# A change to a kernel

A Trainium2 kernel in raw Bass. Each change is traced through the code before it is run; then its result is given, and at the end why.

## The inputs

From the reference program:

~~~python
D_MODEL = 1024
BATCH = 1
SEQ = 512
DEPTH = 2
N_MEM = 256
NORM_EPS = 1e-6
NEG_INF = -1e30
ATTN_BLOCK = 128
LRU_WIDTH = 1024
LRU_BLOCKS = 16
LRU_BLOCK_DIM = LRU_WIDTH // LRU_BLOCKS
CONV_WIDTH = 4
LRU_C = 8.0
LRU_A_MIN = 0.9
LRU_A_MAX = 0.999
DIL_GROUPS = ((128, 1), (512, 4), (2048, 16))
DIL_HEADS = 4
DIL_HEAD_DIM = 128
DIL_WIDTH = DIL_HEADS * DIL_HEAD_DIM
DIL_QKV = len(DIL_GROUPS) * DIL_WIDTH
MEM_HEADS = 4
MEM_HEAD_DIM = 64
MEM_WIDTH = MEM_HEADS * MEM_HEAD_DIM
NSA_HEADS = 16
NSA_KV_GROUPS = 2
NSA_HEADS_PER_GROUP = NSA_HEADS // NSA_KV_GROUPS
NSA_HEAD_DIM = 64
NSA_WIDTH = NSA_HEADS * NSA_HEAD_DIM
NSA_KV = NSA_KV_GROUPS * NSA_HEAD_DIM
CMP_BLOCK = 32
CMP_STRIDE = 16
SLC_BLOCK = 64
SLC_TOP_N = 8
WIN_SIZE = 512
PHI_HIDDEN = 256
SEL_FORCE = 1e6
N_EVEN = (DEPTH + 1) // 2
N_ODD = DEPTH // 2
HAWK_IN_SPLITS = (LRU_WIDTH, LRU_WIDTH, DIL_QKV, DIL_QKV, DIL_QKV, DIL_WIDTH, MEM_WIDTH, MEM_WIDTH)
HAWK_IN = sum(HAWK_IN_SPLITS)
MEM_LEN = 256
def setup_inputs(seed=0):
    out = dict(first_inputs(seed))
    for name, value in second_inputs(seed + 1).items():
        if name != "x":
            out[name + "_2"] = value
    return out
def setup_inputs(seed=0):
    import zlib
    import numpy as np
    out = dict(_drawn_inputs(seed))
    spreads = {}
    factors = {'hawk_norm': 5.693,
     'hawk_gate_a_b': 8.0,
     'hawk_gate_x_b': 8.0,
     'hawk_mem_norm': 8.0,
     'nsa_norm': 7.273,
     'nsa_pe_k': 8.0,
     'nsa_pe_v': 2.949,
     'nsa_mem_norm': 8.0,
     'mem_2': 3.609,
     'lambda_q1_2': 4.649,
     'lambda_k1_2': 4.924,
     'lambda_q2_2': 8.0,
     'lambda_k2_2': 6.804,
     'diff_subln_g_2': 38.924,
     'w_mem_kv_2': 3.529,
     'w_br_mem_2': 3.528,
     'router_bias_2': 6.895}
    for name, (base, spread) in spreads.items():
        noise = np.random.default_rng([zlib.crc32(name.encode()), seed]).standard_normal(out[name].shape)
        drawn = base * np.exp(spread * noise) if base else spread * noise
        out[name] = __import__('jax').numpy.asarray(drawn.astype(out[name].dtype))
    for name, factor in factors.items():
        out[name] = (out[name] * factor).astype(out[name].dtype)
    return out
~~~

## The kernel

This version passes the check below. Parts that the changes do not touch are left out, as marked.

~~~python
import itertools
from collections import namedtuple
from contextlib import ExitStack, contextmanager
import concourse.bass as bass
import numpy as np
from concourse import mybir
F32 = mybir.dt.float32
F32R = mybir.dt.float32r
I32 = mybir.dt.int32
ALU = mybir.AluOpType
ACT = mybir.ActivationFunctionType
AX_X = mybir.AxisListType.X
P = 128
BANK = 512
SEQ = 512
TT = SEQ // P
D = 1024
# ... lines 18 to 24 left out
DIL_GROUPS, DIL_HEADS, DIL_HD = 3, 4, 128
# ... lines 26 to 29 left out
NSA_HEADS, NSA_GROUPS, NSA_HD = 16, 2, 64
CMP_BLOCK, CMP_STRIDE = 32, 16
N_CMP = (SEQ - CMP_BLOCK) // CMP_STRIDE + 1
# ... lines 33 to 40 left out
MAX_BLOCKS = N_EXPERTS + MAX_OVER
# ... lines 42 to 52 left out
    ps = ident = columns = w_slots = col = fetched = n_fetched = early = n_early = expert_fetched = router_loaded = None
# ... lines 54 to 88 left out
def as_r(ap):
    t = ap.tensor
    if t.name not in rounded_views:
        nc, offset = places[t.name]
        rounded_views[t.name] = nc.alloc_sbuf_tensor_at(f"{t.name}_r", list(t.shape), F32R, offset=offset)
    return bass.AP(rounded_views[t.name], ap.offset, ap.ap)
# ... lines 95 to 99 left out
    pe.matmul(out, as_r(left[1]), as_r(right[0]), start=start, stop=False)
    pe.matmul(out, as_r(left[0]), as_r(right[1]), start=False, stop=False)
    return pe.matmul(out, as_r(left[0]), as_r(right[0]), start=False, stop=stop)
# ... lines 103 to 105 left out
def split(dve, hi, lo, rounded, at, done):
    dve.tensor_copy(as_r(hi), lo).then_inc(rounded, 1)
    dve.wait_ge(rounded, at)
    dve.tensor_tensor(as_r(lo), lo, as_r(hi).bitcast(F32), ALU.subtract).then_inc(done, 1)
# ... lines 110 to 116 left out
def start_first(sp, m, loads):
    for i, (dst, src) in enumerate(loads):
        sp.dma_start(dst, src).then_inc(m.early[i], 16)
    m.n_early += 1
def take_first(sp, m, loaded):
    for i in range(2):
        sp.wait_ge(m.early[i], 16 * m.n_early)
# ... lines 124 to 131 left out
def projection(nc, m, xT, jobs, ahead=False, early=False, beside=None, angles=None, rider=None):
    ps = m.ps
    Chunk = namedtuple("Chunk", "job c per tile low turn wn read")
    plan, tiles, lows, turns, weighted, read = [], 0, 0, 0, 0, 0
# ... lines 136 to 164 left out
        kind, col, w, first_col, toks_of = job["kind"], j * P, job["width"], 0, [j]
# ... lines 166 to 184 left out
    with stage(nc, "weights_loaded*4", "rounded", "weights_split*2", "first_loaded*2", "first_rounded", "first_split", "pair_read", "tile_ready", "tile_taken",
# ... lines 186 to 219 left out
        def _(dve):
# ... lines 221 to 244 left out
            def low_of_turned(raw, hi, scale, c, j, turn):
                dve.wait_ge(s.hi_taken, turn + j + 1)
                dve.scalar_tensor_tensor(out=as_r(raw[:, 4 * c + j, :]), in0=angles.turned[:, (turn + j) % 2, :], scalar=scale,
                                         in1=as_r(hi[:, 4 * c + j, :]).bitcast(F32), op0=ALU.mult, op1=ALU.subtract).then_inc(s.lo_taken, 1)
            def low_of_first():
                hi, lo = weight_part(m, 0)
                w = plan[0].job["width"]
                for k in range(4):
                    dve.wait_ge(s.first_rounded, k + 1)
                    dve.tensor_tensor(as_r(lo[:, k, 0:w]), lo[:, k, 0:w], as_r(hi[:, k, 0:w]).bitcast(F32),
                                      ALU.subtract).then_inc(s.first_split, 1)
# ... lines 256 to 324 left out
        def _(act):
# ... lines 326 to 332 left out
            for k in range(4):
# ... lines 334 to 336 left out
                act.activation(as_r(hi[:, k, 0:w]), lo[:, k, 0:w], ACT.Copy).then_inc(s.first_rounded, 1)
# ... lines 338 to 421 left out
def output_product(nc, m, yT, w, x, rescale=1.0, rider=None, norm=None):
# ... lines 423 to 426 left out
    with Tensors(nc) as sb, stage(nc, "weights_loaded*2", "first_loaded*2", "rounded", "y_rounded", "y_split", "first_rounded", "first_split",
                                  "weights_split", "read", "before_loaded", "before_scaled", "turned", "taken", *rider.names, *(NORM_SIGNALS if norm else ())) as (block, s):
        t_ = norm_tensors(sb) if norm else None
        before = t_.scratch[:, TT - 1, :] if norm else None
# ... lines 431 to 510 left out
        def _(act):
            w_hi, w_lo = weight_part(m, 0)
            for k in range(K):
                if k < steps[0][2]:
                    act.wait_ge(s.first_loaded[k // 2], 16)
                    act.activation(as_r(w_hi[:, k, :]), w_lo[:, k, :], ACT.Copy).then_inc(s.first_rounded, 1)
                act.activation(as_r(hi[:, k, :]), yT[k], ACT.Copy).then_inc(s.y_rounded, 1)
            if rider.act:
                rider.act(act, s)
            if norm:
                open_root(act, s, t_)
                if norm.before is not None:
                    act.wait_ge(s.before_loaded, 16)
                    act.activation(before, before, ACT.Copy, scale=rescale).then_inc(s.before_scaled, 1)
                else:
                    for t in range(TT):
                        act.activation(x[:, t, :], x[:, t, :], ACT.Copy, scale=rescale).then_inc(s.rescaled, 1)
                def take_columns(t):
                    for half in range(2):
                        act.wait_ge(s.turned, 2 * t + half + 1)
                        act.activation(norm.columns[:, 4 * half:4 * half + 4, t * P:(t + 1) * P], turned_half(t, half), ACT.Copy).then_inc(s.taken, 1)
# ... lines 532 to 539 left out
        def _(dve):
# ... lines 541 to 562 left out
            for q, (n, k0, ks) in enumerate(steps):
                w_hi, w_lo = weight_part(m, q % 2)
                for k in range(k0, k0 + ks) if n == 0 else ():
                    if q == 0:
                        dve.wait_ge(s.first_rounded, k + 1)
                        dve.tensor_tensor(as_r(w_lo[:, k, :]), w_lo[:, k, :], as_r(w_hi[:, k, :]).bitcast(F32), ALU.subtract).then_inc(s.first_split, 1)
                    dve.wait_ge(s.y_rounded, k + 1)
                    dve.tensor_tensor(as_r(yT[k]), yT[k], as_r(hi[:, k, :]).bitcast(F32), ALU.subtract).then_inc(s.y_split, 1)
# ... lines 571 to 590 left out
    return bag(pieces=running(len(u["pieces"]) for u in units),
               chunks=running(len(u["chunks"]) for u in units),
               dve_copies=running(sum(c["by"] == "dve" for c in u["chunks"]) for u in units),
               act_copies=running(sum(c["by"] == "act" for c in u["chunks"]) for u in units),
               products=running(u.get("products") is not None for u in units),
               closed=running(u["closes"] for u in units),
               scaled=running(len(u["pieces"]) if u["scales"] else 0 for u in units),
               mixed=running(len(u["pieces"]) if u["mixes"] else 0 for u in units))
def piece(mms, at, n, col, stat=0, parts=1, ready=None):
    return bag(mms=mms, at=at, n=n, col=col, stat=stat, parts=parts, ready=ready)
# ... lines 601 to 607 stand in the diff
    outs = [k for k, u in enumerate(units) if u.get("finish")]
    room = [flat(w[:, :, :]) for w in m.w_slots]
    width = 1280
    n_tables = tables["n"] if tables else 0
    quads = tables.get("build_quad") if tables else None
# ... lines 613 to 625 stand in the diff
        def e(k, p):
            return e_of[k % n_buf][:, p.col:p.col + p.n]
        def score_ap(p):
            return ps[:, p.at:p.at + p.n]
        def key_place(k, c):
            u = units[k]
            if u["kind"] == "cmp":
                return cmp_keys[:, u["quad"] % 2, :]
            return by_key[k % n_keys][:, c["dst"]:c["dst"] + c["n"]]
        def keys_left(k):
            old = k - n_keys
            if old < 0:
                return 0
            return cnt.products[old + (1 if units[old].get("products") is not None or not units[old]["chunks"] else 2)]
        def part(p, ap, i):
            size = p.n // p.parts
            return ap[:, i * size:(i + 1) * size]
# ... lines 643 to 648 stand in the diff
            elif units[old]["chunks"]:
                eng.wait_ge(s.turned, cnt.chunks[old + 1])
            else:
                eng.wait_ge(s.turned, cnt.chunks[old + 2])
# ... lines 653 to 656 left out
        def _(sp):
            for dst, src in loads:
                sp.dma_start(dst, src).then_inc(s.table_loaded, 16)
            for rows in zero_rows:
                sp.dma_start(rows.rearrange("(b p) d -> p b d", p=P),
                             zeros[:, :].unsqueeze(1).broadcast_to([P, MAX_BLOCKS, D])).then_inc(s.cleared, 16)
            if zero_rows:
                sp.wait_ge(s.cleared, 16 * len(zero_rows))
            if early:
                for place in (1, 2):
                    wait_left(sp, max(k for k in range(n_units) if k % n_buf == place))
                start_first(sp, m, early)
        @block.tensor
        def _(pe):
            def scores(k):
# ... lines 672 to 677 stand in the diff
                            mm = pe.matmul(out, left, right, start=i == 0, stop=i == len(mms) - 1)
                    mm.then_inc(s.scores_ready, 1)
            def turn(k):
                u = units[k]
# ... lines 682 to 692 left out
                for c in u["chunks"]:
                    for col, at in c["turns"]:
                        mm = pe.transpose(ps[:, at:at + P], held[:, col:col + P], m.ident[:, :])
                    mm.then_inc(s.turned, 1)
            def product(k):
# ... lines 698 to 708 left out
                if u.get("paired"):
                    products = u["products"](by_key[(k - 1) % n_keys], by_key[k % n_keys], cmp_keys)
                else:
                    products = [(slice(0, P), *p) for p in u["products"](by_key[k % n_keys], cmp_keys)]
                for n, (to, left, right, col, n_cols) in enumerate(products):
# ... lines 714 to 719 stand in the diff
                if k < len(idle):
                    idle_products(pe, m, idle[k])
                if 0 <= k - lag < n_units:
                    turn(k - lag)
                if 0 <= k - lag - 1:
                    product(k - lag - 1)
        @block.vector
        def _(dve):
# ... lines 728 to 733 left out
            def scan(k):
# ... lines 735 to 738 left out
                if u["kind"] == "cmp":
                    dve.wait_ge(s.scores_ready, cnt.pieces[k + 1])
                    dve.wait_ge(s.quad_tabled, u["quad"] + 1)
# ... lines 742 to 746 left out
                elif u["kind"] == "table":
                    if u.get("head") is not None:
                        dve.wait_ge(s.tabled, u["head"] + 1)
                    for n, p in enumerate(u["pieces"]):
                        dve.wait_ge(s.scores_ready, cnt.pieces[k] + p.ready)
                        dve.tensor_tensor_reduce(e(k, p), score_ap(p), u["tables"][n], -1.0, 3.0e38, ALU.add, ALU.min,
                                                 nt[:, p.stat:p.stat + 1]).then_inc(s.scanned, 1)
                else:
                    for n, p in enumerate(u["pieces"]):
                        dve.wait_ge(s.scores_ready, cnt.pieces[k] + n + 1)
                        dve.tensor_reduce(nt[:, p.stat:p.stat + p.parts], score_ap(p).rearrange("p (a n) -> p a n", a=p.parts), AX_X,
                                          ALU.max, negate=True).then_inc(s.scanned, 1)
                if mode == "joined" and u["closes"]:
# ... lines 760 to 762 left out
                    dve.tensor_tensor(spread[:, :, :], low_top[:, :].unsqueeze(1).broadcast_to([P, 3, TT]), tops,
                                      ALU.subtract).then_inc(s.spread_found, 1)
# ... lines 765 to 785 left out
                        link(dve.tensor_reduce(tot, e(k, u["pieces"][0]).rearrange("p (a n) -> p a n", n=32), AX_X, ALU.add))
# ... lines 787 to 821 left out
        def _(act):
            def exponent(k):
# ... lines 824 to 827 left out
                for n, p in enumerate(u["pieces"]):
                    act.wait_ge(s.scanned, cnt.pieces[k] + n + 1)
                    if u["kind"] == "cmp":
# ... lines 831 to 845 left out
            def copy(k):
                for n, c in enumerate(units[k]["chunks"]):
                    if c["by"] == "act":
                        act.wait_ge(s.turned, cnt.chunks[k] + n + 1)
                        if keys_left(k):
                            act.wait_ge(s.multiplied, keys_left(k))
                        act.activation(key_place(k, c), ps[:, c["at"]:c["at"] + c["n"]], ACT.Copy).then_inc(s.copied_act, 1)
            def finish(k):
# ... lines 854 to 859 stand in the diff
                if 0 <= k - lag < n_units:
                    copy(k - lag)
                if 0 <= k - lag - 1:
                    finish(k - lag - 1)
        @block.gpsimd
        def _(pool):
            def build(head):
                if head >= tables.get("n_rows", 2):
                    pool.wait_ge(s.scanned, tables["free"](head, cnt))
                tables["build"](pool, head).then_inc(s.tabled, 1)
            def build_quad(q):
                if q >= 2:
                    pool.wait_ge(s.scanned, tables["free_quad"](q, cnt))
                quads(pool, q).then_inc(s.quad_tabled, 1)
            def scale(k):
                u = units[k]
                w = wt[:, k % n_slots, :]
                for n, p in enumerate(u["pieces"]):
                    if u["kind"] == "cmp":
# ... lines 879 to 885 left out
            if loads:
                pool.wait_ge(s.table_loaded, 16 * len(loads))
# ... lines 888 to 922 left out
def stacked_scores(out, q, k):
    return [(out, [(as_r(q), as_r(k[:, 0, :])), (as_r(q), as_r(k[:, 1, :]))])]
def memory_columns(nc, m, heads, hd, score_mms, value_of, finish, early):
    per = P // hd
    units = []
# ... lines 928 to 956 left out
    units = []
# ... lines 958 to 971 left out
def memory_heads_64(nc, m, qms, kms, vm, yT, first, early):
    column_attention(nc, m, memory_pairs(m, qms, kms, vm, gated_by(yT, first), lambda h: 1024 * (h % 2), 2048), 2, 2, 3, 3, "alone",
                     early=early, n_keys=3)
def lru_rider(sb, m, a, xa, yT, steps):
# ... lines 976 to 983 left out
    def sync(sp, s):
        sp.wait_ge(s.zeroed, 2)
# ... lines 986 to 1036 left out
        return dict(kind="G", chunks=1, width=BANK, parts=range(4), ready=ready, product=product, before=before, take=take)
# ... lines 1038 to 1067 left out
    def pool(eng, s):
        for blk in blocks:
            eng.memset(blk[:, :, :], 0.0).then_inc(s.zeroed, 1)
# ... lines 1071 to 1088 left out
        def job(name, chunks, width, kind, take, skip=0):
# ... lines 1090 to 1137 left out
def normed_columns(nc, m, x, gain, xT, mem, mem_gain, memT, rows, pieces, blank=(), start=None):
    mem_rows, mem_normed = [flat(w[:, 0:4, :]).rearrange("p (t d) -> p t d", t=MT) for w in m.w_slots]
    with Tensors(nc) as sb, stage(nc, "x_loaded*4", "mem_loaded", "zeroed", "vectors_loaded", "vectors_turned", "columned", "opened",
# ... lines 1141 to 1150 left out
        def _(sp):
            if start:
                sp.dma_start(m.ident[:, :], start["ident"]).then_inc(s.vectors_loaded, 16)
# ... lines 1154 to 1156 left out
            if start:
                sp.wait_ge(s.zeroed, 1)
# ... lines 1159 to 1165 left out
        def _(pe):
            if start:
                pe.wait_ge(s.vectors_loaded, 16 * (len(placed) + 1))
                for g in range(2):
                    pe.transpose(m.ps[:, 7 * BANK + g * P:7 * BANK + (g + 1) * P], vectors[:, g, :], m.ident[:, :]).then_inc(s.vectors_turned, 1)
# ... lines 1171 to 1189 left out
        def _(act):
# ... lines 1191 to 1205 left out
            for k in range(2 * DK):
                if k == 2:
                    act.wait_ge(s.inverted, 2)
                    for t in range(MT):
                        act.activation(mem_normed[:, t, :], mem_rows[:, t, :], ACT.Copy, scale=inv[:, TT + t:TT + t + 1]).then_inc(s.mem_scaled, 1)
                act.wait_ge(s.turned, k + 1)
                to, g, n = (xT, gain, SEQ) if k < DK else (memT, mem_gain, N_MEM)
                act.activation(as_r(to.hi[:, k % DK, :]), bank(k, n), ACT.Copy, scale=g[:, k % DK:k % DK + 1]).then_inc(s.taken, 1)
        @block.vector
        def _(dve):
            dve.memset(opened[:, :], 1.0).then_inc(s.opened, 1)
            if start:
                dve.memset(vectors[:, :, :], 0.0).then_inc(s.zeroed, 1)
# ... lines 1219 to 1233 left out
            for k in range(2 * DK):
                dve.wait_ge(s.taken, k + 1)
                to, g, n = (xT, gain, SEQ) if k < DK else (memT, mem_gain, N_MEM)
                dve.scalar_tensor_tensor(out=as_r(to.lo[:, k % DK, :]), in0=bank(k, n), scalar=g[:, k % DK:k % DK + 1],
                                         in1=as_r(to.hi[:, k % DK, :]).bitcast(F32), op0=ALU.mult, op1=ALU.subtract).then_inc(s.split, 1)
# ... lines 1239 to 1252 left out
def dilated(nc, m, a, qT, kT, v, yT, spare, early):
    slopes = alibi_slopes(DIL_GROUPS * DIL_HEADS)
    with Tensors(nc) as sb:
# ... lines 1256 to 1264 left out
        units = []
# ... lines 1266 to 1286 left out
        tables = dict(n=DIL_HEADS, build=build, free=lambda h, cnt: cnt.pieces[DIL_GROUPS * (h - 1)])
        column_attention(nc, m, units, 1, 4, 5, 6, "joined", tables, idle=(8, 3, 3), early=early,
                         loads=[(dist[:, at[g]:at[g + 1]], a[name]) for g, name in enumerate(("dist_near", "dist_by4", "dist_by16"))])
# ... lines 1290 to 1299 left out
def compress(nc, m, a, kc, vc, k_cmp, v_cmp, gates, tables):
# ... lines 1301 to 1304 left out
    with Tensors(nc) as sb, stage(nc, "w1_loaded*8", "w2_loaded", "tables_loaded", "zeroed", "embedded", "sums_ready", "sums_taken", "turned",
# ... lines 1306 to 1309 left out
        off = sb("offset", [P, 4])
# ... lines 1311 to 1314 left out
        def _(sp):
# ... lines 1316 to 1319 left out
            sp.dma_start(tables.causal[:, :], a["dist_causal"]).then_inc(s.tables_loaded, 16)
            sp.dma_start(tables.cmp_tab[:, :, :], a["dist_cmp"]).then_inc(s.tables_loaded, 16)
# ... lines 1322 to 1328 left out
        def _(pe):
            def turn(i):
                pe.wait_ge(s.sums_taken, i + 1)
                for h in range(2):
                    n = 2 * i + h
                    pe.transpose(m.ps[:, (4 + n) * BANK:(4 + n) * BANK + rows], sums[0:rows, i, h * P:(h + 1) * P],
                                 m.ident[0:rows, 0:rows]).then_inc(s.turned, 1)
# ... lines 1336 to 1352 left out
            for g in range(NSA_GROUPS):
                for h in range(2):
                    mm = pe.matmul(m.ps[0:N_CMP, BANK + g * NSA_HD:BANK + (g + 1) * NSA_HD],
                                   hid[:, 2 + h, g * N_CMP:(g + 1) * N_CMP], w2[1][:, h, :], start=h == 0, stop=h == 1)
# ... lines 1357 to 1359 left out
        def _(pool):
            pool.memset(tables.zeros[:, :], 0.0)
        @block.vector
        def _(dve):
            for t in src:
                dve.memset(t[:, :, SEQ:], 0.0).then_inc(s.zeroed, 1)
# ... lines 1366 to 1372 stand in the diff
            dve.tensor_scalar(g, g, sees_any[:, 0:1], None, ALU.mult)
            for n in range(4):
                dve.wait_ge(s.turned, n + 1)
                at = (4 + n) * BANK + n_col - 1
                dve.tensor_copy(off[:, n:n + 1], m.ps[:, at:at + 1]).then_inc(s.offset, 1)
# ... lines 1378 to 1386 stand in the diff
                                    m.ps[0:N_CMP, BANK + g * NSA_HD:BANK + (g + 1) * NSA_HD]).then_inc(s.offset, 1)
            dve.wait_ge(s.offset, 9)
        @block.scalar
        def _(act):
            for i in range(2):
                act.wait_ge(s.sums_ready, i + 1)
                act.activation(sums[0:rows, i, :], m.ps[0:rows, (2 + i) * BANK:(2 + i) * BANK + PHI], ACT.Copy).then_inc(s.sums_taken, 1)
            for n in range(4):
                act.wait_ge(s.offset, n + 1)
                blocks = m.ps[:, (4 + n) * BANK:(4 + n) * BANK + NSA_GROUPS * per_group].rearrange("p (g n) -> p g n", n=per_group)
                act.activation(hid[:, n, :].rearrange("p (g n) -> p g n", n=N_CMP), blocks[:, :, 0:N_CMP], ACT.Silu,
                               bias=off[:, n:n + 1]).then_inc(s.hidden, 1)
            act.wait_ge(s.offset, 9)
            for g in range(NSA_GROUPS):
                for i in range(2, 4):
                    act.activation(v_cmp[32 * i:32 * i + N_CMP, g, i // 2, 64 * (i % 2):64 * (i % 2) + 64],
                                   m.ps[0:N_CMP, BANK + g * NSA_HD:BANK + (g + 1) * NSA_HD], ACT.Copy)
def stack_halves(dst, per, scale=1.0):
    def hi(act, bank, c, j):
        for h in range(2):
            n = 2 * (per * c + j) + h
            ins = act.activation(as_r(dst[0:64, n, :]), bank[64 * h:64 * h + 64, :], ACT.Copy, scale=scale)
        return ins
    def low(dve, bank, c, j):
        for h in range(2):
            n = 2 * (per * c + j) + h
            ins = dve.scalar_tensor_tensor(out=as_r(dst[64:128, n, :]), in0=bank[64 * h:64 * h + 64, :], scalar=scale,
                                           in1=as_r(dst[0:64, n, :]).bitcast(F32), op0=ALU.mult, op1=ALU.subtract)
        return ins
    return bag(hi=hi, low=low)
def twice_halves(dst, per=1):
    def hi(act, bank, c, j):
        for h in range(2):
            n = 2 * (per * c + j) + h
            for to in range(2):
                ins = act.activation(as_r(dst[64 * to:64 * to + 64, n, 0, :]), bank[64 * h:64 * h + 64, :], ACT.Copy)
# ... lines 1423 to 1441 left out
def nsa_layer(nc, m, a, x, moe):
# ... lines 1443 to 1445 left out
    with Tensors(nc) as sb:
        yT = sb("nsa_yT", [P, NSA_OUT // P, SEQ])
        with Tensors(nc) as sb1:
            qs = sb1("q_stack", [P, NSA_HEADS, SEQ])
            kc, vc = (sb1(n, [P, NSA_GROUPS, SEQ + CMP_BLOCK]) for n in ("kc", "vc"))
            ks, kw = (sb1(n, [P, NSA_GROUPS, 2, SEQ]) for n in ("ks", "kw"))
            vs, vw = (sb1(n, [P, TT, NSA_GROUPS, 192]) for n in ("vs", "vw"))
            gates = sb1("gates", [P, TT, 3 * NSA_HEADS])
            qms, kms, vm = memory_rooms(m)
            with Tensors(nc) as sb2:
# ... lines 1456 to 1458 left out
                normed_columns(nc, m, x, m.col["nsa_norm"], xT, a["mem"][0], m.col["nsa_mem_norm"], memT, rows_in(qs),
                               job_pieces(keys), [vs, vw, vm])
                mem_k, mem_v, mem_q = memory_jobs(qms, kms, vm, a["nsa_w_mem_kv"][0], memT, job("qm", 1, 256, "T", None))
                ks_, kw_, qs_ = twice_halves(ks), twice_halves(kw), stack_halves(qs, 4, NSA_HD ** -0.5)
                projection(nc, m, xT, [
                    dict(keys, take=take_part([take_halves(kc, 1), take_halves(vc, 1), no_index(ks_.hi), no_index(kw_.hi)]),
                         parts=[("T", i * P, P) for i in range(4)], low=[None, None, indexed(ks_.low), indexed(kw_.low)]),
                    dict(job("vs", 1, 2 * P + 3 * NSA_HEADS, "N", take_values(vs, vw, gates)),
                         spans=[(0, NSA_COLS["vs"], P), (P, NSA_COLS["vw"], P + 3 * NSA_HEADS)]),
                    mem_k,
                    dict(job("q", 2, 512, "T", qs_.hi), low=qs_.low),
                    mem_v,
                    job("z", 2, 512, "T", take_T(yT, ACT.Silu)),
# ... lines 1472 to 1478 stand in the diff
            nsa_attention(nc, m, a, qs, ks, kw, k_cmp, vs, vw, v_cmp, gates, yT, moe, tables,
                          memory_pairs(m, qms, kms, vm, gated_by(yT, 8), lambda h: 0, 1536),
                          first_loads(m, a["nsa_w_out"][0], pieces_of(NSA_OUT // P)[0][1]))
        with Tensors(nc) as sb1:
            output_product(nc, m, [yT[:, k, :] for k in range(NSA_OUT // P)], a["nsa_w_out"][0], x, rider=tables_rider(sb1, m, a))
def alibi_slopes(n):
    return [float(v) for v in np.exp2(-8.0 * np.arange(1, n + 1) / n).astype(np.float32)]
def nsa_attention(nc, m, a, qs, ks, kw, k_cmp, vs, vw, v_cmp, gates, yT, moe, tables, memory, early):
    causal, cmp_tab, zeros = tables
    with Tensors(nc) as sb:
        rows = sb("table_rows", [P, 4, SEQ])
        quads = sb("table_quads", [P, 2, TT, 4, 32])
# ... lines 1491 to 1502 stand in the diff
                    def products(even_keys, odd_keys, cmp_keys, h0=h0, b=b, v_=v_, g=g, q=q):
                        cmp = [] if b else [(slice(0, P), v_cmp[:, g, (h0 % 4) // 2, :], cmp_keys[:, q % 2, :], 0, SEQ)]
                        sides = [[(slice(64 * i, 64 * i + 64), *p) for p in causal_products(keys, lambda j: v_[:, j, g, 64:128])]
                                 for i, keys in enumerate((even_keys, odd_keys))]
                        return cmp + [p for both in zip(*sides) for p in both]
                    for h in (h0, h0 + 1):
                        unit_of[h, b] = len(units)
                        more = dict(products=products, paired=True, out=6 + (h // 2) % 2, first=b == 0,
                                    finish=(lambda dve, bank, n=h // 2: gated_by(yT)(dve, bank, n)) if b else None) if h > h0 else {}
                        units.append(unit(
                            "table", head=h, opens=b == 0, gate=gates[:, :, 3 * h + b + 1],
                            tables=causal_tables(rows[:, h % 4, :]),
# ... lines 1515 to 1521 stand in the diff
        def build_quad(pool, q):
            for n in range(4):
                ins = pool.tensor_scalar(quads[:, q % 2, :, n, :], cmp_tab[:, :, :], -slopes[4 * q + n], 1.0, ALU.mult, ALU.mult)
# ... lines 1525 to 1531 stand in the diff
    c2 = float(np.float32(np.round((2 * np.pi - c1) * 2 ** 21) / 2 ** 21))
    c3 = float(np.float32(2 * np.pi - c1 - c2))
    memT, minus_lam = m.late.memT, m.late.minus_lam
# ... lines 1535 to 1554 left out
    def turn(ks):
        def run(pe, s):
            pe.wait_ge(s.mem_loaded, 16)
            for k in ks:
                if k >= 4:
                    pe.wait_ge(s.mem_split, k - 3)
                for t in range(MT):
                    mm = pe.transpose(m.ps[:, bank_of(k) + t * P:bank_of(k) + (t + 1) * P], rows[:, t, k * P:(k + 1) * P], m.ident[:, :])
# ... lines 1563 to 1566 left out
    def mem_low(ks):
        def run(dve, s):
            for k in ks:
                dve.wait_ge(s.mem_taken, k + 1)
                dve.tensor_tensor(as_r(memT.lo[:, k, :]), m.ps[:, bank_of(k):bank_of(k) + N_MEM], as_r(memT.hi[:, k, :]).bitcast(F32),
                                  ALU.subtract).then_inc(s.mem_split, 1)
        return run
    def act(eng, s):
        for k in range(DK):
            eng.wait_ge(s.mem_turned, k + 1)
            eng.activation(as_r(memT.hi[:, k, :]), m.ps[:, bank_of(k):bank_of(k) + N_MEM], ACT.Copy).then_inc(s.mem_taken, 1)
# ... lines 1578 to 1626 left out
def diff_attention(nc, m, a, q, k, v, minus_lam, mask, early):
# ... lines 1628 to 1635 left out
    units = []
    for h in range(DA_HEADS):
# ... lines 1638 to 1640 left out
        units.append(unit("table", causal_pieces(m, score_mms(h, 1)), causal_chunks(1536, "act", "act", "act"), mixes=True,
                          tables=causal_tables(mask), products=lambda keys, cmp_keys, value=value: causal_products(keys, value),
# ... lines 1643 to 1666 left out
def merge_branches(nc, m, xT, w_gates, branches, norm, mergedT, early):
    steps = [(n, b) for n in range(2) for b in range(3)]
    pieces = []
# ... lines 1670 to 1674 left out
    with Tensors(nc) as sb, stage(nc, "weights_loaded*2", "first_loaded*2", "early_rounded", "first_split", "rounded", "y_split",
# ... lines 1676 to 1762 left out
        def _(act):
            def round_early(hi, lo):
                for k in range(4):
                    act.activation(as_r(hi[:, k, :]), lo[:, k, :], ACT.Copy).then_inc(s.early_rounded, 1)
            hi, lo = weight_part(m, 0)
            for k in (0, 2):
                act.wait_ge(s.first_loaded[k // 2], 16)
                for i in (k, k + 1):
                    act.activation(as_r(hi[:, i, :]), lo[:, i, :], ACT.Copy).then_inc(s.early_rounded, 1)
# ... lines 1772 to 1775 left out
            act.activation(as_r(chooser[:, :, :]), m.ident[0:DA_HEADS, 0:DA_HEADS].unsqueeze(2).broadcast_to([DA_HEADS, DA_HEADS, P]),
                           ACT.Copy).then_inc(s.chooser_ready, 1)
# ... lines 1778 to 1787 left out
        def _(dve):
# ... lines 1789 to 1799 left out
            def scale_heads(heads):
# ... lines 1801 to 1805 left out
                dve.wait_ge(s.normed, heads[-1] + 1)
# ... lines 1807 to 1856 left out
def round_piece(act, hi, raw, done):
    act.activation(as_r(flat(hi)), flat(raw), ACT.Copy).then_inc(done, 1)
def split_piece(dve, hi, raw, done):
    dve.tensor_tensor(as_r(flat(raw)), flat(raw), as_r(flat(hi)).bitcast(F32), ALU.subtract).then_inc(done, 1)
def route(block, s, sb, m, c, x, moe, hi, raw, fetched, first_rows, xe, picked_bank, turn_first, tail):
# ... lines 1862 to 1904 left out
    def _(act):
        act.activation(lgT[:, :], logit_bank, ACT.Copy).then_inc(s.logits_out, 1)
# ... lines 1907 to 1911 left out
        for half in range(2):
            act.wait_ge(s.rows_picked, half + 1)
            act.activation(xe[:, half * 512:(half + 1) * 512], m.ps[:, (picked_bank + half) * BANK:(picked_bank + half + 1) * BANK],
                           ACT.Copy).then_inc(s.rows_taken, 1)
# ... lines 1916 to 1923 left out
    def _(dve):
# ... lines 1925 to 1947 left out
        dve.tensor_tensor(lg[:, :, :], lg[:, :, :], spread(best[:, :], N_EXPERTS), ALU.subtract).then_inc(s.centred, 1)
# ... lines 1949 to 1993 left out
        dve.tensor_copy(moe.slot[:, :], flat(slot[:, :, :])).then_inc(s.placed, 1)
        link(dve.tensor_scalar(cnt[:, 0:1], end[:, N_EXPERTS - 1:N_EXPERTS], 1.0, None, ALU.add))
        dve.tensor_copy(moe.n_late[:, :], cnt[:, 0:1]).then_inc(s.tabled, 1)
# ... lines 1997 to 2004 left out
        dve.tensor_tensor(moe.late_row[:, 0:MAX_OVER], beyond, c.number[:, 1:1 + MAX_OVER], ALU.add).then_inc(s.tabled, 1)
        dve.memset(moe.late_expert[:, MAX_OVER:], 1).then_inc(s.tabled, 1)
        dve.memset(moe.late_row[:, MAX_OVER:], SECOND_BLOCK).then_inc(s.tabled, 1)
# ... lines 2008 to 2030 left out
    after = {}
# ... lines 2032 to 2053 left out
def route_and_run_experts(nc, m, a, layer, kept, x, router, moe, raw, hi):
    F = D_FF // P
    order, room, after, uses = ring_plan()
# ... lines 2057 to 2061 left out
    with Tensors(nc) as sb, stage(nc, *names, f"loaded*{RAW_ROOMS}", *(f"first_{n}" for n in names), "first_loaded*6", "first_y_left", "x_scaled", "tail_made", "tail_turned", "tail_taken", "gathered*8", "joined", *ROUTE_SIGNALS) as (block, s):
# ... lines 2063 to 2091 left out
        def _(sp):
# ... lines 2093 to 2103 left out
            with sp.Fori(0, late) as i:
# ... lines 2105 to 2107 left out
                sp.dma_start(xe[:, :], rows_at(moe.x_rows, row)).then_inc(s.first_x_loaded, 16)
# ... lines 2109 to 2112 left out
            sp.dma_start(xe[:, :], rows_at(moe.x_rows, MAX_OVER + 2)).then_inc(s.x_loaded, 16)
# ... lines 2114 to 2116 left out
            for job in order:
                b, p = job
                if job in after:
                    if p == DOWN[0] and b + 1 < N_EXPERTS:
                        sp.wait_ge(s.x_turned, 2 * (b - 1))
                        sp.dma_start(xe[:, :], rows_at(moe.x_rows, MAX_OVER + b + 1)).then_inc(s.x_loaded, 16)
# ... lines 2123 to 2215 left out
        def _(act):
            def round_x(x, turned, at_, done):
                for half in range(2):
                    act.wait_ge(turned, at_ + (half + 1))
                    act.activation(as_r(flat(x.hi[:, 4 * half:4 * half + 4, :])), bank(x_bank + half), ACT.Copy).then_inc(done, 1)
            def silu(done):
                act.activation(sg[:, :], bank(gate_bank), ACT.Silu).then_inc(done, 1)
            def round_h(done):
                act.activation(as_r(flat(hT.hi[:, :, :])), bank(turn_bank), ACT.Copy).then_inc(done, 1)
            def take_out(done, to=ye[:, :]):
                for n in range(2):
                    act.activation(to[:, n * 512:(n + 1) * 512], bank(out_bank + n), ACT.Copy).then_inc(done, 1)
# ... lines 2228 to 2278 left out
            for b in range(1, N_EXPERTS):
# ... lines 2280 to 2286 left out
                else:
                    for n, at_bank in enumerate((7, x_bank)):
                        act.wait_ge(s.tail_turned, n + 1)
                        act.activation(kept.by_row[:, n, :], bank(at_bank), ACT.Copy).then_inc(s.tail_taken, 1)
# ... lines 2291 to 2304 left out
        def _(dve):
            def split_x(x, rounded, at_, done):
                for half in range(2):
                    dve.wait_ge(rounded, at_ + (half + 1))
                    rows = slice(4 * half, 4 * half + 4)
                    dve.tensor_tensor(as_r(flat(x.lo[:, rows, :])), bank(x_bank + half), as_r(flat(x.hi[:, rows, :])).bitcast(F32),
                                      ALU.subtract).then_inc(done, 1)
            def hidden(done):
                dve.tensor_tensor(h[:, :], sg[:, :], bank(up_bank), ALU.mult).then_inc(done, 1)
            def split_h(done):
                dve.tensor_tensor(as_r(flat(hT.lo[:, :, :])), bank(turn_bank), as_r(flat(hT.hi[:, :, :])).bitcast(F32),
                                  ALU.subtract).then_inc(done, 1)
# ... lines 2317 to 2379 left out
        def _(pool):
            late = n_late(pool)
            with pool.Fori(0, late) as i:
                pool.wait_ge(s.first_out_taken, 2 * i + 4)
                pool.dma_start(rows_at(moe.y_rows, i), ye[:, :]).then_inc(s.first_y_stored, 16)
# ... lines 2385 to 2389 left out
            for b in range(1, KEPT):
                pool.wait_ge(s.out_taken, 2 * b)
                pool.dma_start(rows_at(moe.y_rows, MAX_OVER + b), ye[:, :]).then_inc(s.y_stored, 16)
            pool.wait_ge(s.y_stored, 16 * (KEPT - 1))
            for t in range(TT):
# ... lines 2395 to 2398 left out
                for i in range(2):
                    n = i * TT + t
                    pool.indirect_dma_start(out=gathered[2 * t + i], out_offset=None, in_=moe.y_rows,
                                            in_offset=bass.IndirectOffsetOnAxis(ap=moe.slot[:, n:n + 1], axis=0)).then_inc(s.gathered[2 * t + i], 16)
# ... lines 2403 to 2411 left out
def high_columns(act, s, m, xT, t):
    for half in range(2):
        act.wait_ge(s.turned, 2 * t + half + 1)
        act.activation(as_r(xT.hi[:, 4 * half:4 * half + 4, t * P:(t + 1) * P]), turned_bank(m, t, half), ACT.Copy).then_inc(s.taken, 1)
# ... lines 2416 to 2426 left out
        mm = pe.matmul(m.ps[:, (2 * t + half) * BANK:(2 * t + half + 1) * BANK], kept.by_row[:, n, t * P:(t + 1) * P],
                       kept.rows[n][:, half * 512:(half + 1) * 512], start=n == 0, stop=n == len(kept.rows) - 1)
    return mm
def combine_and_norm(nc, m, x, kept, norm, xT, pieces, out):
    with Tensors(nc) as sb, stage(nc, "spread", "shift_loaded", "shift_rounded", "shift_split", "turned", "taken", "stored", "scaled", *NORM_SIGNALS) as (block, s):
# ... lines 2432 to 2483 left out
        def _(act):
            def scale(t):
                act.wait_ge(s.centred, t + 1)
                act.wait_ge(s.step, 4 * t + 4)
                act.activation(x[:, t, :], t_.scratch[:, t, :], ACT.Copy, scale=t_.inv[:, t:t + 1]).then_inc(s.scaled, 1)
# ... lines 2489 to 2499 left out
        def _(dve):
# ... lines 2501 to 2508 left out
            if xT:
                dve.tensor_copy(as_r(picks[:, :, :]), m.ident[0:DK, 0:DK].unsqueeze(2).broadcast_to([DK, DK, P])).then_inc(s.shift_split, 1)
# ... lines 2511 to 2668 left out
def program(nc, a, out):
    with Tensors(nc) as sb, nc.psum_tensor("ps", [P, 8 * BANK], F32) as ps:
        m = Chip()
        m.ps, m.col = ps, {}
        m.router_loaded = nc.alloc_semaphore("router_loaded")
        m.expert_fetched = nc.alloc_semaphore("expert_fetched")
        m.early, m.n_early = [nc.alloc_semaphore(f"first_half_{i}") for i in range(2)], 0
        m.fetched, m.n_fetched = nc.alloc_semaphore("pieces_fetched"), 0
        m.ident = sb("ident", [P, P])
# ... lines 2678 to 2682 left out
        moe = bag(
            x_rows=nc.dram_tensor("expert_x_rows", (MAX_BLOCKS * P, D), F32, kind="Internal").ap(),
            y_rows=nc.dram_tensor("expert_y_rows", (MAX_BLOCKS * P, D), F32, kind="Internal").ap(),
# ... lines 2686 to 2693 left out
def kernel(**inputs):
# ... lines 2695 to 2704 left out
    result = run_bass_kernel_spmd(nc, [arrays], core_ids=[0])
    return result.results[0]["out"]
~~~

## The check

Each version is built for the chip and then run in the instruction-level simulator with its race detector on. The run must end, and the outputs must be finite and agree with the reference within bounds. A version can fail by a data race, a semaphore race, a deadlock, NaN or inf, wrong values, a read of memory that it has not written, or a refusal by the build. The simulator fills memory that was never written with NaN and refuses most reads of bytes that still belong to an earlier tile.

## Change 1, to the kernel above

~~~diff
--- before.py
+++ after.py
@@ -601,7 +601,7 @@
 def unit(kind, pieces, chunks, closes=True, scales=True, mixes=False, **more):
     return dict(more, kind=kind, pieces=pieces, chunks=chunks, closes=closes, scales=scales, mixes=mixes)
 def column_attention(nc, m, units, n_sets, lag, n_buf, n_slots, mode, tables=None, finish_by="dve", minus_lam=None,
-                     zero_rows=(), zeros=None, loads=(), idle=(), early=(), n_keys=2):
+                     zero_rows=(), zeros=None, loads=(), idle=(), early=(), n_keys=2, cmp_scores=None):
     ps = m.ps
     n_units = len(units)
     cnt = unit_counts(units)
@@ -613,13 +613,14 @@
     last_pass = n_units + lag + 1
     with Tensors(nc) as sb, stage(nc, "scores_ready", "scanned", "spread_found", "exp_done", "factors_done", "weighed", "scaled",
                                   "mixed", "turned", "copied_dve", "copied_act", "multiplied", "out_taken", "step", "tabled",
-                                  "quad_tabled", "cleared", "table_loaded") as (block, s):
+                                  "quad_tabled", "cleared", "table_loaded", "cmp_made", "cmp_copied") as (block, s):
         places_ = [room[b // 3][:, (b % 3) * width:(b % 3 + 1) * width] for b in range(min(6, n_buf + n_keys))]
         for _ in range(n_buf + n_keys - 6):
             places_.append(sb("more_scores", [P, width])[:, :])
         e_of, by_key = places_[:n_buf], places_[n_buf:]
         ntop, total, wt = (sb(x, [P, n_slots, 16 if quads else TT]) for x in ("minus_top", "total", "weight"))
         cmp_keys = sb("cmp_by_key", [P, 2, SEQ]) if quads else None
+        cmp_rows = sb("cmp_rows", [P, len(cmp_scores), SEQ]) if cmp_scores else None
         if mode == "joined":
             low_top, norm = sb("lowest", [P, TT]), sb("norm", [P, TT])
             spread, factor = sb("spread", [P, 3, TT]), sb("factor", [P, 3, TT])
@@ -643,6 +644,8 @@
         def group_slots(tensor, k, n):
             first = (k - n + 1) % n_slots
             return tensor[:, first:first + n, :]
+        def cmp_bank(q):
+            return 4 + q
         def wait_left(eng, old):
             if units[old]["mixes"]:
                 eng.wait_ge(s.mixed, cnt.mixed[old + 1])
@@ -672,6 +675,15 @@
                 if k >= n_sets:
                     ready = s.scanned if units[k - n_sets]["kind"] != "plain" else s.exp_done
                     pe.wait_ge(ready, cnt.pieces[k - n_sets + 1])
+                if units[k]["kind"] == "cmp":
+                    q = units[k]["quad"]
+                    pe.wait_ge(s.cmp_copied, q + 1)
+                    for t in range(TT):
+                        mm = pe.transpose(ps[:, t * P:(t + 1) * P], cmp_rows[:, q, t * P:(t + 1) * P], m.ident[:, :])
+                    mm.then_inc(s.scores_ready, 1)
+                    return
+                if k == 1 and cmp_scores:
+                    pe.wait_ge(s.cmp_copied, len(cmp_scores))
                 for p in units[k]["pieces"]:
                     for out, mms in p.mms:
                         for i, (left, right) in enumerate(mms):
@@ -714,6 +726,10 @@
                     mm = pe.matmul(ps[to, out + col:out + col + n_cols], left, right, start=u["first"] and n < u.get("starts", 1),
                                    stop=bool(u.get("finish")) and n >= len(products) - (2 if u.get("paired") else 1))
                 mm.then_inc(s.multiplied, 1)
+            for q, heads in enumerate(cmp_scores or ()):
+                for i, (left, right) in enumerate(heads):
+                    mm = pe.matmul(ps[32 * i:32 * i + 32, cmp_bank(q) * BANK:(cmp_bank(q) + 1) * BANK], left, right, start=True, stop=True)
+                mm.then_inc(s.cmp_made, 1)
             for k in range(last_pass):
                 if k < n_units:
                     scores(k)
@@ -854,6 +870,9 @@
                 if units[k].get("finish") and finish_by == "act":
                     act.wait_ge(s.multiplied, cnt.products[k + 1])
                     units[k]["finish"](act, ps[:, units[k]["out"] * BANK:(units[k]["out"] + 1) * BANK]).then_inc(s.out_taken, 1)
+            for q in range(len(cmp_scores or ())):
+                act.wait_ge(s.cmp_made, q + 1)
+                act.activation(cmp_rows[:, q, :], ps[:, cmp_bank(q) * BANK:(cmp_bank(q) + 1) * BANK], ACT.Copy).then_inc(s.cmp_copied, 1)
             for k in range(last_pass):
                 if k < n_units:
                     exponent(k)
@@ -1366,7 +1385,7 @@
             dve.wait_ge(s.zeroed, 2)
             for t, name in zip(src, "kv"):
                 dve.tensor_copy(t[:, 0, SEQ::2], m.col[f"nsa_pe_{name}"][:, 0:n_pos]).then_inc(s.embedded, 1)
-            dve.memset(as_r(k_cmp[:, :, :, :]).bitcast(F32), 0.0).then_inc(s.zeroed, 1)
+            dve.memset(k_cmp[:, :, :], 0.0).then_inc(s.zeroed, 1)
             dve.memset(v_cmp[:, :, :, :], 0.0).then_inc(s.zeroed, 1)
             dve.wait_ge(s.tables_loaded, 48)
             g = gates[:, 0, 0:3 * NSA_HEADS:3]
@@ -1378,9 +1397,8 @@
             dve.wait_ge(s.zeroed, 4)
             dve.wait_ge(s.result_ready, 2)
             result = m.ps[:, 0:N].rearrange("p (g n) -> p g n", n=N_CMP)
-            dve.tensor_copy(as_r(k_cmp[:, :, 0, 0:N_CMP]), result).then_inc(s.offset, 1)
+            dve.tensor_copy(k_cmp[:, :, 0:N_CMP], result).then_inc(s.offset, 1)
             dve.wait_ge(s.offset, 5)
-            dve.tensor_tensor(as_r(k_cmp[:, :, 1, 0:N_CMP]), result, as_r(k_cmp[:, :, 0, 0:N_CMP]).bitcast(F32), ALU.subtract)
             for g in range(NSA_GROUPS):
                 for i in range(2):
                     dve.tensor_copy(v_cmp[32 * i:32 * i + N_CMP, g, i // 2, 64 * (i % 2):64 * (i % 2) + 64],
@@ -1472,7 +1490,7 @@
                     mem_q,
                     job("zm", 1, 256, "T", take_T(yT, ACT.Silu, first=8, per=2)),
                 ], ahead=True)
-            k_cmp = sb1("k_cmp", [P, NSA_GROUPS, 2, 32])
+            k_cmp = sb1("k_cmp", [P, NSA_GROUPS, 32])
             v_cmp = sb1("v_cmp", [P, NSA_GROUPS, 2, P])
             tables = bag(causal=sb1("causal", [P, SEQ]), cmp_tab=sb1("cmp_tab", [P, TT, 32]), zeros=sb1("zeros", [P, D]))
             compress(nc, m, a, kc, vc, k_cmp, v_cmp, gates, tables)
@@ -1491,12 +1509,12 @@
         units, unit_of = [], {}
         for q in range(NSA_HEADS // 4):
             g = q // 2
+            if q in (1, 2):
+                units += memory[2 * q - 2:2 * q]
             unit_of["cmp", q] = len(units)
             units.append(unit(
                 "cmp", quad=q, gate=gates[:, :, 12 * q:12 * q + 12:3], table=quads[:, q % 2, :, :, :].rearrange("p t h n -> p (t h n)"),
-                pieces=[piece([x for t in range(TT) for i in range(4)
-                               for x in stacked_scores(m.ps[:, t * P + i * 32:t * P + (i + 1) * 32], qs[:, 4 * q + i, t * P:(t + 1) * P],
-                                                       k_cmp[:, g, :, :])], 0, SEQ, 0)],
+                pieces=[piece(None, 0, SEQ, 0)],
                 chunks=[dict(by="dve", at=1536, n=512, dst=0, turns=[(t * P, 1536 + t * P) for t in range(TT)])]))
             for h0 in (4 * q, 4 * q + 2):
                 for b, (k_, v_) in enumerate(((ks, vs), (kw, vw))):
@@ -1515,7 +1533,6 @@
                             pieces=causal_pieces(m, lambda out, t, h=h, k_=k_: stacked_scores(out, qs[:, h, t * P:(t + 1) * P],
                                                                                               k_[:, g, :, 0:(t + 1) * P])),
                             chunks=causal_chunks(1536), **more))
-        units += memory
         slopes = alibi_slopes(NSA_HEADS)
         def build(pool, head):
             return pool.tensor_scalar(rows[:, head % 4, :], causal[:, :], -slopes[head], 1.0, ALU.mult, ALU.mult)
@@ -1525,7 +1542,8 @@
             return ins
         tables = dict(n=NSA_HEADS, build=build, build_quad=build_quad, n_rows=4, free=lambda head, cnt: cnt.pieces[unit_of[head - 4, 1] + 1],
                       free_quad=lambda q, cnt: cnt.pieces[unit_of["cmp", q - 2] + 1])
-        column_attention(nc, m, units, 1, 3, 4, 4, "alone", tables, zero_rows=(moe.x_rows, moe.y_rows), zeros=zeros, idle=(6, 4, 4, 2), early=early, n_keys=4)
+        column_attention(nc, m, units, 1, 3, 4, 4, "alone", tables, zero_rows=(moe.x_rows, moe.y_rows), zeros=zeros, idle=(6, 4, 4, 2), early=early, n_keys=4,
+                         cmp_scores=[[(k_cmp[:, q // 2, :], qs[:, 4 * q + i, :]) for i in range(4)] for q in range(NSA_HEADS // 4)])
 def tables_rider(sb, m, a):
     magic = 1.5 * 2.0 ** 23
     c1 = 6.28125
~~~

### Trace

1. The hunks in order.
- `column_attention` gains `cmp_scores`, semaphores `cmp_made` and `cmp_copied`, and an SBUF tensor `cmp_rows` [128, 4, 512].
- `cmp_bank(q)` names PSUM banks 4 to 7.
- PE `scores` of a cmp unit becomes four transposes into bank 0. At k = 1 it waits for all four copies.
- A PE prologue makes 16 matmuls, and an ACT prologue makes four copies.
- `k_cmp` becomes [P, 2, 32] plain F32, and its low-part subtraction is removed.
- `units` places `memory[0:2]` before quad 1 and `memory[2:4]` before quad 2, and drops the append at the end.
- The call passes four lists of four (key, query) pairs.

2. Are the bytes of `k_cmp` complete and ordered? `dve.memset(k_cmp[:, :, :], 0.0)` increments `zeroed`. `dve.wait_ge(s.zeroed, 4)` stands before `dve.tensor_copy(k_cmp[:, :, 0:N_CMP], result)`, so the same-engine overlap has a semaphore. N_CMP = (512-32)//16+1 = 31, so column 31 stays zero and nothing is NaN. `offset` counts 4 for the offsets, 5 for this copy and 9 with four v copies, matching `wait_ge(s.offset, 9)`. The removed subtraction carried no increment, so no wait loses its source. The copy's PSUM source is one DVE input, and its output is SBUF.

3. Is the arithmetic the same? `stack_halves` puts the high part of q in partitions 0:64 and the low part in 64:128. The former product added high key and low key against that stack. The new one takes the unsplit key against the whole stack, so it gives k·(hi+lo), provided that `result` repeats the key in both halves. The former copy over all P partitions used the same `result` for the same stack, so that holds. Neither operand is wrapped in `as_r`, so both are F32. Unit 0's query has width 512 and the output is one full bank.

4. Are the matmul outputs legal? For i = 0..3 the output starts at partition 0, 32, 64, 96 with M = 32. The Trainium skill's PSUM page says that `first_mm` clears bits per bank and written quadrant. Four `start=True` groups in different quadrants of bank 4+q therefore do not disturb one another, and each is a single matmul with `stop=True`. The contraction starts at partition 0, so all four use the same row tile. The TensorE page allows output starts 0/32/64/96. All 128 partitions of the bank are written before ACT reads them.

5. Is the prologue ordered? MATMULs complete in program order by the TensorE page, so an increment on i = 3 covers the four. ACT waits for `cmp_made` of 1, 2, 3, 4 in turn. PE never waits inside the prologue, so no cycle forms: ACT finishes all four copies before `exponent(0)`. PE `scores(0)` waits for `cmp_copied` of 1, then reads `cmp_rows[:, 0, ...]`. The increments come from one engine only, at 1, 2, 3, 4.

6. Is the layout right after the turn? `cmp_rows[:, q, t*P:(t+1)*P]` has rows 32i+n and columns tokens. Transposed into `ps[:, t*P:(t+1)*P]` it places tokens on partitions and (i, n) at t*128+32i+n. The removed pieces wrote exactly `t * P + i * 32`. Bank 0 is fully written, so the DVE read of 512 columns meets the table's `(t h n)` order. The transposes increment `scores_ready` once, and the piece count is one, so `cnt.pieces` agrees. `piece(None, ...)` has no reader of `mms` in the printed lines, because `return` precedes the loop.

7. Can banks 4 to 7 be overwritten while ACT still copies? Table scores reach at most column 1280, in banks 0 to 2. Turns from 1536 touch banks 3 to 5 and first run at pass 3. Products into 6 and 7 start at pass 6. PE at k = 1 waits for `cmp_copied` of 4, before all of these. One thing runs earlier: `idle_products(pe, m, idle[0])` follows `scores(0)`, when only the first copy is guaranteed. Its output bank is in omitted lines. If it wrote bank 5, 6 or 7 it would race with the copies; the printed lines do not show that. This remains open.

8. Does the moved memory disturb score reuse? Quad 0 occupies units 0 to 8 (one cmp and eight table units). With one unit per memory head, which `lambda h` suggests and the omitted body decides, memory sits at 9 and 10, and cmp quad 1 at 11. Memory then follows at 20 and 21 after quad 1's units 11 to 19, and quad 2's cmp is 22. The last unit is 39, as before. PE at unit 11 waits by the kind of unit 10: `exp_done` for "plain", else `scanned`, up to `cnt.pieces[11]`. That is before the transposes write bank 0.

9. Do keys and tables follow? `unit_of` is filled after the insertion, so `free` and `free_quad` give shifted indices. For the even head at unit 12, whose key slot is 0, `old` = 8 is the product unit and `keys_left` is `cnt.products[9]`. Copy 12 runs at pass 15 and product 8 ran at pass 12, so no cycle. A paired product takes (k-1)%4 and k%4; insertion falls only between quads, never inside a pair. `cmp_keys` slot 0 is rewritten at unit 22; its quad-0 readers were before unit 9 and precede it by many chained waits. Pool's build loop is omitted; its printed waits name units long past.

10. Output banks: table pairs alternate 6, 7, and a memory pair now falls between a 7 and a 6. If memory's bank is 6, two consecutive outputs share it. The wait on `out_taken` is in omitted lines; whether it goes by bank or by distance two is not visible. A second open place.

11. Early loads: places 1 and 2 now end at units 37 and 38, both table units with chunks. `wait_left` waits for their turns through `cnt.chunks[38]` and `[39]`, so the scores there have been read.

12. Space: `cmp_rows` adds 8192 bytes per partition and `k_cmp` gives back 256. The full total cannot be formed, but the earlier stage in this same scope held `xT` and `memT` parts of about 48 KiB in `sb2`, now released. The attention tensors `rows`, `quads`, two `more_scores`, `cmp_keys` and `cmp_rows` come to about 8+4+10+4+8 = 34 KiB, plus 8.5 KiB of tables and `v_cmp`. That stays under the earlier peak.

13. Weighing: no printed line gives a certain fault. The riskiest new access is ACT's read of banks 5 to 7, closed for all printed PE writes by `pe.wait_ge(s.cmp_copied, len(cmp_scores))`. Left over are the idle products' bank and the output wait for the interleaved memory units; either would appear as a race. The forecast is a pass, with a data race as the main alternative.

Verdict before the run: it passes the check (chance of passing: 66 in 100).

### Result

The version read memory that it had not written, or went out of bounds.

~~~text
RuntimeError: Attempt to read data for sbuf tensor q_stack_50 (id: 67) accessed memory that's potentially conflicting with
  - q_stack_50_r_4721 (line 93, 
~~~

## Trying a fix

The message, cut after `line 93,`, says that a read of tensor `q_stack_50` meets bytes that conflict with `q_stack_50_r_4721`. Line 93 is inside `as_r`, which allocates that F32R tensor at the same offset. `stack_halves` writes the query stack only through `as_r(dst[...])`, and the removed `stacked_scores` call read it through `as_r(q)`. The new `cmp_scores` list hands `qs[:, 4 * q + i, :]` to the PE prologue plain, so the matmul reads the tensor that was never written. That list set the fault off. The repair must read through the written tensor yet keep F32 for the unsplit key: `as_r(...).bitcast(F32)`, as `split` does. Wrapping at the call leaves the prologue general. `k_cmp` and `cmp_rows` are written and read plain, so they need nothing.

~~~diff
--- before.py
+++ after.py
@@ -1544,5 +1544,5 @@
                       free_quad=lambda q, cnt: cnt.pieces[unit_of["cmp", q - 2] + 1])
         column_attention(nc, m, units, 1, 3, 4, 4, "alone", tables, zero_rows=(moe.x_rows, moe.y_rows), zeros=zeros, idle=(6, 4, 4, 2), early=early, n_keys=4,
-                         cmp_scores=[[(k_cmp[:, q // 2, :], qs[:, 4 * q + i, :]) for i in range(4)] for q in range(NSA_HEADS // 4)])
+                         cmp_scores=[[(k_cmp[:, q // 2, :], as_r(qs[:, 4 * q + i, :]).bitcast(F32)) for i in range(4)] for q in range(NSA_HEADS // 4)])
 def tables_rider(sb, m, a):
     magic = 1.5 * 2.0 ** 23
~~~

All 16 prologue matmuls now read the query stack through the tensor that `stack_halves` wrote, while both operands stay F32. Bytes, shapes and semaphore counts do not change, and no space is added. The refused read came early, so it may hide later faults: the bank that `idle_products` writes while ACT still copies banks 5 to 7, and the left-out `out_taken` wait for the interleaved memory units. Those two open places are the main weight against a likely pass. Chance of passing: 76 in 100.

The patched version failed with a data race.

~~~text
PsumBankConflict: PSUM bank conflict (core 0): Activation READ(ps) and the earlier PE WRITE(ps) both use PSUM bank 7, partitions 0-31, and nothing orders them: the earlier instruction is PE instruction #3164 and engine Activation is only synchronized with PE instructions through #3154. Two engines may not access one 2048-byte PSUM bank within the same 32-partition quadrant at the same time, reads included and whether or not their bytes overlap (here partitions 0-127 on PE and 0-127 on Activation): the bank is one single-ported RAM per partition and the hardware does not arbitrate. On trn2 the NEFF runs to completion and NRT reports TRAINIUM_NC_ERROR_TYPE_PSUM_COLLISION (NRT_EXEC_COMPLETED_WITH_ERR, code 1004), a colliding read can return corrupted data and a colliding Activation or DVE write is mostly dropped; measured for every pairing of a PE write, an Activation read or write and a DVE read or write in one block, clean across quadrants and across banks. Order the two with a semaphore wait, or put them on different banks. (neuron-cc's scheduler fences such pairs, in a pass concours
~~~

### A second try, on top of the first

The run shows that the first fault is gone: the `q_stack` read is accepted, and a race it hid now shows. ACT reads PSUM bank 7 while PE #3164 writes it, with ACT ordered only after PE #3154. `cmp_bank(3)` is 7, so the read is the fourth prologue copy. After the prologue, `scores(0)` waits for `cmp_copied` of 1 and transposes into bank 0; then `idle_products(pe, m, idle[0])` runs in the same pass. The wait for all four copies stands only at k = 1, so #3164 is likely an idle product in bank 7. This is the open place of trace step 7. PE must wait for all copies before its first idle product. Raising the wait of the cmp branch does that.

~~~diff
--- before.py
+++ after.py
@@ -678,5 +678,5 @@
                 if units[k]["kind"] == "cmp":
                     q = units[k]["quad"]
-                    pe.wait_ge(s.cmp_copied, q + 1)
+                    pe.wait_ge(s.cmp_copied, len(cmp_scores))
                     for t in range(TT):
                         mm = pe.transpose(ps[:, t * P:(t + 1) * P], cmp_rows[:, q, t * P:(t + 1) * P], m.ident[:, :])
~~~

Unit 0 is a cmp unit, so PE now waits for all four copies before any transpose or idle product, and every later write to banks 4 to 7 follows. The copies depend only on `cmp_made`, which PE raises earlier without waiting, so no deadlock forms. The wait at k = 1 becomes redundant but harmless. What remains is trace step 10: a memory output beside a table output in one bank, under a left-out `out_taken` wait. Chance of passing: 77 in 100.

The patched version passed the check.

The run confirms both patches together in the simulator; the patched version was not run on a chip. The first cures the refused read. The second cures the race but adds more order than needed: unit 0's transposes need only the first copy, so their overlap with the other three is given up. A wait between `scores(0)` and `idle_products` would keep it, and the wait at k = 1 is now redundant. That the write was an idle product was a guess at left-out lines. The first try called the plain `q_stack` "never written". That is not shown: `rows_in(qs)` hands the same tensor to an earlier stage, and its body is left out. What is shown is that the query data were written through `as_r`.

## Why change 1 failed

For most reads, two names over the same bytes do not stand for each other in the checker: such a read must use the name under which the bytes were last written. The rule comes from the message and from the statement under "The check" about bytes that still belong to an earlier tile. Before the change, every printed attention read of the stack went through `as_r(q)` in `stacked_scores`.

On a chip both names are one address and the data were written in an earlier stage, so for this fault only the checker objects.

The second fault is real on a chip as well. The Trainium skill's PSUM page says that two engines may not be in one bank and quadrant at once, and that the hardware does not arbitrate. A PE write there must be ordered after ACT's read by a semaphore. Before the change there were no prologue copies, so the idle products of pass 0 had no such read to meet.

The trace in hindsight. Step 3 missed the first fault. Its sentence "Neither operand is wrapped in `as_r`, so both are F32" is true of the dtype, but it treated the dropped wrapper as a matter of dtype alone. It did not ask under which name the query stack's bytes were last written. `stack_halves`, the body of `as_r` and the code's habit of writing `as_r(hi...).bitcast(F32)` wherever rounded bytes are read as F32 gave the answer. Step 2 checked `k_cmp`, and no step did the same for `qs`. Step 13 carried the miss on: "no printed line gives a certain fault" was false, since the plain read of `qs` and its writes under `as_r` are both printed.

Step 7 found the second fault and left it open, because the bank of the idle products is in omitted lines. The second run showed that the order was in fact missing. Step 13 named ACT's read of banks 5 to 7 as the riskiest access, which the second run bore out for bank 7, but it set against it a wait at k = 1 that comes after the idle products of pass 0. That open place deserved more weight against a pass.

Step 10's question about a shared output bank is not touched by either patch, and the patched version passed with it.

To carry over. When an edit drops a view wrapper such as `as_r` from an operand, find the name under which those bytes were last written and check that the new read uses that name, not only that the dtype is legal. When it gives PSUM banks a new reader, order that read by semaphores against every access of another engine to the same bank and quadrant, whether earlier or later, filler products included.
